# A change to a kernel

A Trainium2 kernel in Tile. Each change is traced through the code before it is run; then its result is given, and at the end why.

## The inputs

From the reference program:

~~~python
D_MODEL = 1024
BATCH = 1
SEQ = 1024
DEPTH = 1
DEC_BATCH = 8
DEC_SEQ = 8
PAST_LEN = 2048
PAGE_SIZE = 128
HEAD_DIM = 64
HEADS_PER_GROUP = 4
ATTN_GROUPS = ((128, 1), (512, 4), (2048, 16))
N_HEADS = HEADS_PER_GROUP * len(ATTN_GROUPS)
ATTN_WIDTH = N_HEADS * HEAD_DIM
ATTN_OUT_WIDTH = HEADS_PER_GROUP * HEAD_DIM
N_BUCKETS = 32
MAX_DISTANCE = 2048
QUERY_BLOCK = 128
POOL_WINDOWS = (2, 4, 8, 16)
POOL_WIDTH = D_MODEL // 2
POOL_GROUP_WIDTH = POOL_WIDTH // len(POOL_WINDOWS)
POOL_STATE = max(POOL_WINDOWS) - 1
D_FF = ((8 * D_MODEL // 3 + 127) // 128) * 128
EPS = 1e-6
IN_WIDTH = 3 * ATTN_WIDTH + POOL_WIDTH + 2 * D_MODEL
IN_SPLITS = (ATTN_WIDTH, 2 * ATTN_WIDTH, 3 * ATTN_WIDTH,
             3 * ATTN_WIDTH + POOL_WIDTH, 3 * ATTN_WIDTH + POOL_WIDTH + D_MODEL)
kernel_name = "hybrid_dilated_attn_pool_macaron_step"
_drawn_inputs = setup_inputs
def setup_inputs(seed: int = 0) -> dict:
    key = jax.random.key(seed)
    ks = jax.random.split(key, 24)
    f32 = jnp.float32
    def nrm(k, shape, s=1.0):
        return jax.random.normal(k, shape, f32) * s
    def gain(k, shape):
        return 1.0 + 0.05 * jax.random.normal(k, shape, f32)
    win_len = [min(win, PAST_LEN) for win, _ in ATTN_GROUPS]
    return {
        "x_prompt": nrm(ks[0], (BATCH, SEQ, D_MODEL)),
        "x_sample": nrm(ks[1], (DEC_BATCH, DEC_SEQ, D_MODEL)),
        "cache_kv_w128": nrm(ks[2], (DEPTH, DEC_BATCH, win_len[0], 2, HEADS_PER_GROUP, HEAD_DIM)),
        "cache_kv_w512": nrm(ks[3], (DEPTH, DEC_BATCH, win_len[1], 2, HEADS_PER_GROUP, HEAD_DIM)),
        "cache_kv_w2048": nrm(ks[4], (DEPTH, DEC_BATCH, win_len[2], 2, HEADS_PER_GROUP, HEAD_DIM)),
        "state_pool": nrm(ks[5], (DEPTH, DEC_BATCH, POOL_STATE, POOL_WIDTH)),
        "rel_bias_table": nrm(ks[6], (N_BUCKETS, N_HEADS), 0.5),
        "norm_ffn1": gain(ks[7], (DEPTH, D_MODEL)),
        "ffn1_w_up": nrm(ks[8], (DEPTH, D_MODEL, 2 * D_FF), D_MODEL ** -0.5),
        "ffn1_w_down": nrm(ks[9], (DEPTH, D_FF, D_MODEL), D_FF ** -0.5),
        "norm_mix": gain(ks[10], (DEPTH, D_MODEL)),
        "w_in": nrm(ks[11], (DEPTH, D_MODEL, IN_WIDTH), D_MODEL ** -0.5),
        "q_norm": gain(ks[12], (DEPTH, N_HEADS, HEAD_DIM)),
        "k_norm": gain(ks[13], (DEPTH, N_HEADS, HEAD_DIM)),
        "pool_w_group": nrm(ks[14], (DEPTH, len(POOL_WINDOWS), POOL_GROUP_WIDTH, POOL_GROUP_WIDTH),
                            POOL_GROUP_WIDTH ** -0.5),
        "pool_scale": gain(ks[15], (DEPTH, POOL_WIDTH)),
        "w_attn_branch": nrm(ks[16], (DEPTH, ATTN_OUT_WIDTH, D_MODEL), ATTN_OUT_WIDTH ** -0.5),
        "w_pool_branch": nrm(ks[17], (DEPTH, POOL_WIDTH, D_MODEL), POOL_WIDTH ** -0.5),
        "w_out": nrm(ks[18], (DEPTH, D_MODEL, D_MODEL), D_MODEL ** -0.5),
        "norm_ffn2": gain(ks[19], (DEPTH, D_MODEL)),
        "ffn2_w_up": nrm(ks[20], (DEPTH, D_MODEL, 2 * D_FF), D_MODEL ** -0.5),
        "ffn2_w_down": nrm(ks[21], (DEPTH, D_FF, D_MODEL), D_FF ** -0.5),
    }
def setup_inputs(seed=0):
    import zlib
    import numpy as np
    out = dict(_drawn_inputs(seed))
    spreads = {}
    factors = {'q_norm': 8.0, 'pool_scale': 2.679, 'norm_ffn2': 3.138}
    for name, (base, spread) in spreads.items():
        noise = np.random.default_rng([zlib.crc32(name.encode()), seed]).standard_normal(out[name].shape)
        drawn = base * np.exp(spread * noise) if base else spread * noise
        out[name] = __import__('jax').numpy.asarray(drawn.astype(out[name].dtype))
    for name, factor in factors.items():
        out[name] = (out[name] * factor).astype(out[name].dtype)
    return out
~~~

## The kernel

This version passes the check below. Parts that the changes do not touch are left out, as marked.

~~~python
import heapq
import math
from contextlib import ExitStack
import numpy as np
import concourse.bass as bass
import concourse.tile as tile
from concourse import mybir
from concourse.masks import make_identity
from concourse._compat import with_exitstack
F32 = mybir.dt.float32
F32R = mybir.dt.float32r
I32 = mybir.dt.int32
AF = mybir.ActivationFunctionType
ALU = mybir.AluOpType
AX = mybir.AxisListType
PSUM = bass.MemoryType.PSUM
DRAM = bass.MemoryType.DRAM
P = 128
D = 1024
KD = D // P
TP = 1024
B = 8
Q = 8
NS = B * Q
T = TP + NS
DFF = 2816
CH = ((0, 360), (360, 360), (720, 368))
AW = 768
OFF_U = 3 * AW
OFF_GA = OFF_U + 512
OFF_GB = OFF_GA + D
EPS = 1e-6
NEG = -1e30
WIN = (128, 512, 2048)
DIL = (1, 4, 16)
KEEP = (128, 512, 1024)
NCLS = (1, 4, 8)
# ... lines 38 to 44 stand in the diff
    oh = np.zeros((33, 4 * BL), np.float32)
    def bucket(d):
        ratio = np.log(np.maximum(d, 1).astype(np.float32) / np.float32(16))
        large = 16 + (ratio / np.float32(math.log(2048 / 16)) * 16).astype(np.int32)
        return np.where(d < 16, d, np.minimum(large, 31))
    for a in range(4):
        g = min(a, 2)
        bk = bucket(DIL[g] * np.arange(129, dtype=np.int32))
        for i in range(BL):
            if a == 3:
                j = (127 - i) // 2 if i % 2 else -1
            elif i < 384:
                j = 255 - i
            else:
                lag = (i - 384) // 8 - (i - 384) % 8
                j = lag // DIL[g] if lag % DIL[g] == 0 else -1
            oh[bk[j] if 0 <= j <= 128 else 32, a * BL + i] = 1.0
    return oh
class Interleaver:
    def __init__(self):
        self.clock, self.heap, self.n, self.due = 0.0, [], 0, 0.0
    def spawn(self, gen, delay=0.0):
        self.due = self.clock
        job = [gen, False, 0]
        if delay:
            self._push(job, delay)
        else:
            self._step(job)
        return job
    def _push(self, job, dt):
        self.n += 1
        job[2] = self.n
# ... lines 77 to 82 left out
    def advance(self, us):
        self.clock += us
        while self.heap and self.heap[0][0] <= self.clock:
            due, n, job = heapq.heappop(self.heap)
            if job[2] == n:
                self.due = due
                self._step(job)
                self.due = self.clock
    def finish(self, job):
        self.due = self.clock
        while job is not None and not job[1]:
            self._step(job)
@with_exitstack
# ... lines 96 to 102 stand in the diff
    kvp = [o.rearrange("a b w t h d -> (a b w) t (h d)") for o in (kvp0, kvp1, kvp2)]
    kvs = [o.rearrange("a b w t h d -> (a b) w (t h d)") for o in (kvs0, kvs1, kvs2)]
    xp, xs = x_prompt[0], x_sample.rearrange("b q d -> (b q) d")
    yp, ys = y_prompt[0], y_sample.rearrange("b q d -> (b q) d")
# ... lines 107 to 113 stand in the diff
    ps = ctx.enter_context(tc.tile_pool(name="ps", bufs=4, space=PSUM))
    dr = ctx.enter_context(tc.tile_pool(name="dr", bufs=1, space=DRAM))
    def psa():
        return ps.tile([P, 512], F32, tag="a", name="psa")
    def psb():
        return ps.tile([P, 512], F32, tag="b", name="psb")
    def tmp():
# ... lines 121 to 128 stand in the diff
    for i, gn in enumerate((norm_ffn1, norm_mix, norm_ffn2)):
# ... lines 130 to 136 stand in the diff
    V.memset(neg, NEG)
    h_hi = hp.tile([P, KD, T], F32R, name="h_hi")
    h_lo = hp.tile([P, KD, T], F32R, name="h_lo")
    x_scr = dr.tile([P, KD, T], F32, name="x_scr")
    y_scr = dr.tile([4, P, T], F32, name="y_scr")
    t_scr = dr.tile([2 * KD, P, T], F32, name="t_scr")
    u_scr = dr.tile([TP, 3, UW], F32, name="u_scr")
    q_scr = dr.tile([3, NS, 256], F32, name="q_scr")
    kv_scr = dr.tile([2, 3, NS, 256], F32, name="kv_scr")
    p_scr = dr.tile([NS, 512], F32, name="p_scr")
    o_scr = dr.tile([B * 4 * Q, 64], F32, name="o_scr")
    a_scr = dr.tile([P, 2, T], F32, name="a_scr")
    b_scr = dr.tile([3, NS, 4, 192], F32, name="b_scr")
    f_scr = dr.tile([4, 4, BL], F32, name="f_scr")
    last_load = [None]
    def load(out, in_):
        last_load[0] = nc.sync.dma_start(out=out, in_=in_)
    def pinned_dma(out, in_):
        tc.keep_in_program_order(G.dma_start(out=out, in_=in_))
    copies = []
    for g, w in enumerate(WIN):
        n = (w - 8) * 512
        for b in range(B):
            src, dst = caches[g], kvs[g]
# ... lines 161 to 168 left out
    def some_copies(n):
        for _ in range(min(n, len(copies))):
            o, i = copies.pop()
            with tc.issue_after(last_load[0].ins):
                nc.sync.dma_start(out=o, in_=i)
# ... lines 174 to 192 stand in the diff
                for r in range(0, src.shape[0], 512):
                    m = min(src.shape[0] - r, 512) // P
                    raw = wp.tile([P, 4, 256], F32, tag="wr", name="wr", bufs=3)[:, :m]
# ... lines 196 to 205 stand in the diff
        return w
    def mm3(out, pairs, us=0.0):
        n = len(pairs)
        for i, (lh, ll, rh, rl) in enumerate(pairs):
            if i and us:
                il.advance(us)
            PE.matmul(out, lh, rh, start=i == 0, stop=False)
            PE.matmul(out, lh, rl, start=False, stop=False)
            PE.matmul(out, ll, rh, start=False, stop=i == n - 1)
    def proj(w, half, c, hi, lo, ks=(0, KD)):
        if hi is h_hi:
# ... lines 217 to 224 stand in the diff
    clock_after = [0.0]
    def go():
        us, clock_after[0] = clock_after[0], 0.0
        il.advance(us)
    def rsqrt(v, y, t):
        V.tensor_scalar(out=t.bitcast(I32), in0=v.bitcast(I32), scalar1=1, scalar2=None,
                        op0=ALU.logical_shift_right)
        V.tensor_scalar(out=y.bitcast(I32), in0=t.bitcast(I32), scalar1=-1, scalar2=0x5f3759df,
                        op0=ALU.mult, op1=ALU.add)
        for _ in range(3):
# ... lines 235 to 237 left out
    def norm(xt, c, gi):
        c0, n = CH[c]
        accs = []
        for eng, ks in ((V, (0, 1, 2, 3, 4)), (G, (5, 6, 7))):
            acc = tmp()[:, :n]
            S.activation(acc, xt[:, ks[0], c0:c0 + n], AF.Square)
            for k in ks[1:]:
                sq = tmp()[:, :n]
                S.activation(sq, xt[:, k, c0:c0 + n], AF.Square)
                eng.tensor_tensor(out=acc, in0=acc, in1=sq, op=ALU.add)
            accs.append(acc)
        V.tensor_tensor(out=accs[0], in0=accs[0], in1=accs[1], op=ALU.add)
        yield 5.5
        pieces = [(0, P), (P, P), (2 * P, n - 2 * P)]
        o = psb()
        for i, (a, m) in enumerate(pieces):
            PE.matmul(o[:, i:i + 1], accs[0][:, n - P:n] if m < P else accs[0][:, a:a + P],
                      ones[:, 0:1], start=True, stop=True)
        st = tmp_pool[0].tile([P, 3, 3], F32, tag="nst", name="nst", bufs=2)
        V.tensor_scalar(out=st[:, 0], in0=o[:, 0:3], scalar1=1.0 / D, scalar2=EPS, op0=ALU.mult,
                        op1=ALU.add)
        rsqrt(st[:, 0], st[:, 1], st[:, 2])
        dg = tmp()[:, :n]
        for i, (a, m) in enumerate(pieces):
            V.tensor_scalar(out=dg[:, a:a + m], in0=ident[:, P - m:], scalar1=st[:, 1, i:i + 1],
                            scalar2=None, op0=ALU.mult)
        yield 5
        normed(xt, c, gi, dg)
    def normed(xt, c, gi, dg):
        c0, n = CH[c]
        r = psb()[:, :n]
        PE.matmul(r, ones, dg, start=True, stop=True)
# ... lines 270 to 277 left out
    def ffn(xt, w_up, w_down, ncopy, hook):
        fctx = ExitStack()
        fp = fctx.enter_context(tc.tile_pool(name="fp", bufs=1, side="right"))
# ... lines 281 to 283 left out
                r = fp.tile([P, D], F32, tag="dr", name="dr", bufs=2)
# ... lines 285 to 289 left out
                    ph = fp.tile([P, 256], F32R, tag="dh", name="dh", bufs=8)
# ... lines 291 to 311 left out
        def gate(w, f, c):
            o = proj(w, f, c, h_hi, h_lo)
            t = tmp()[:, :CH[c][1]]
            S.activation(t, o, AF.Silu)
            go()
            return t
        def up(w, f, c, t, hh, hl):
            c0, n = CH[c]
            o = proj(w, f, c, h_hi, h_lo)
            V.tensor_tensor(out=t, in0=t, in1=o, op=ALU.mult)
            split(hh[:, f, c0:c0 + n], hl[:, f, c0:c0 + n], t)
# ... lines 323 to 344 stand in the diff
                        up(wu, f, c, sil[f, c], hh, hl)
            prev = (j, hh, hl)
        down(*prev, True)
        fctx.close()
    ntile = 9
    xctx = ExitStack()
    xpool = xctx.enter_context(tc.tile_pool(name="xpool", bufs=1))
    xt = xpool.tile([P, KD, T], F32, name="xt")
    tmp_pool[0] = xctx.enter_context(tc.tile_pool(name="tp", bufs=1))
# ... lines 354 to 357 left out
    def biases():
        V.memset(tb[32:33, :], NEG)
        G.dma_start(out=tb[0:32, :], in_=rel_bias_table)
        G.dma_start(out=oh, in_=onehots)
        for g in range(4):
            o = psb()[0:4, :BL]
            hs = 4 * min(g, 2)
            PE.matmul(o, tb[:, hs:hs + 4], oh[:, g * BL:(g + 1) * BL], start=True, stop=True)
            fr = bp.tile([4, BL], F32, tag="fr", name="fr", bufs=3)
            V.tensor_copy(fr, o)
            G.dma_start(out=f_scr[g], in_=fr)
    ictx = ExitStack()
    ip = ictx.enter_context(tc.tile_pool(name="ip", bufs=1, side="right"))
    st = ip.tile([P, 3, ntile], F32, name="ist")
    V.memset(st, 1.0)
    xns = []
    for t in range(ntile):
        rows = P if t < 8 else NS
        xn = ip.tile([P, D], F32, tag="xn", name="xn", bufs=7)
        load(xn[:rows], xp[t * P:(t + 1) * P, :] if t < 8 else xs)
        xns.append(xn)
    for c, (c0, n) in enumerate(CH):
        tiles = range(3 * c, 3 * c + 3)
        for t in tiles:
            rows = P if t < 8 else NS
            sq = ip.tile([P, D], F32, tag="sq", name="sq", bufs=1)
# ... lines 384 to 398 left out
        V.tensor_scalar(out=st[:, 0, ts], in0=st[:, 0, ts], scalar1=1.0 / D, scalar2=EPS,
                        op0=ALU.mult, op1=ALU.add)
# ... lines 401 to 414 left out
    def fbias(g, off, ap):
        return bass.AP(tensor=f_scr.tensor, offset=f_scr.offset + g * 4 * BL + off, ap=ap)
    for g in range(3):
        G.dma_start(out=b_scr[g][:, :, P:], in_=neg.unsqueeze(1).to_broadcast([NS, 4, NS]))
# ... lines 419 to 428 left out
        c0, n = CH[c]
        G.dma_start(out=x_scr[:, :, c0:c0 + n], in_=xt[:, :, c0:c0 + n])
# ... lines 431 to 437 left out
    qp = qctx.enter_context(tc.tile_pool(name="qp", bufs=2, side="right"))
    def xq():
        return qp.tile([P, 512], F32, tag="xq", name="xq", bufs=3)
# ... lines 441 to 448 left out
    for i in range(15):
        G.memset(rc[:, i:i + 1], 1.0 / (i + 1))
    pinned_dma(out=wgr, in_=pool_w_group[0].rearrange("g c d -> c g d"))
    for t in ups + pa:
        G.memset(t[:, :16], 0.0)
# ... lines 454 to 463 stand in the diff
            if np_ < n:
                S.activation(uss[gi][:, :, 15:23], o[:, np_:n].rearrange("p (b q) -> p b q", q=Q),
                             AF.Copy)
            go()
    xctx.close()
    sctx = ExitStack()
    sp = sctx.enter_context(tc.tile_pool(name="sp", bufs=1))
    s_new = sp.tile([NS, 3, 4, NS], F32, name="s_new")
    sc = [sp.tile([P, NS * 4], F32, name=f"sc{g}") for g in range(3)]
    def pooling():
        o = psb()
        for gi in range(4):
            PE.transpose(out=o[:, gi * 120:(gi + 1) * 120], in_=stn[:, gi * P:(gi + 1) * P],
                         identity=ident[:120, :120])
        for gi in range(4):
# ... lines 479 to 481 left out
        for gi in range(4):
# ... lines 483 to 491 left out
        G.dma_start(out=pool_p[0, 0], in_=tpp)
        G.dma_start(out=p_scr, in_=tps)
        G.dma_start(out=pool_s[0, :, 7:15, :], in_=p_scr.rearrange("(b q) d -> b q d", q=Q))
        yield 5
        for gi in range(4):
# ... lines 497 to 514 left out
            V.scalar_tensor_tensor(out=d[:, TP:].rearrange("p (b q) -> p b q", q=Q),
                                   in0=curs[:, :, 15:], scalar=1.0 / w, in1=uss[gi][:, :, 15:],
                                   op0=ALU.mult, op1=ALU.subtract)
            yield 9
            for c0, n in CH:
                o = psb()[:, :n]
                PE.matmul(o, wgr[:, gi, :], d[:, c0:c0 + n], start=True, stop=True)
# ... lines 522 to 545 stand in the diff
        if g == 1:
# ... lines 547 to 559 stand in the diff
            G.dma_start(out=kvs[g][:, WIN[g] - Q:WIN[g], kind * 256:(kind + 1) * 256],
                        in_=kv_scr[kind, g].rearrange("(b q) d -> b q d", q=Q))
            return
        if g == 0 and t < 7 or g == 1 and t % 2 == 0:
            return
        dst = kvp[g][:, kind, :]
        if g == 0:
            G.dma_start(out=dst, in_=tl)
        elif g == 1:
            G.dma_start(out=dst[t // 2:t // 2 + 509:4], in_=tl)
        else:
            G.dma_start(out=token_rows(dst, 2, t), in_=tl)
    def qkv(g, gp, follow):
# ... lines 573 to 621 stand in the diff
        for i, t in enumerate(tiles):
# ... lines 623 to 698 stand in the diff
            else:
                kt = (t,)
            nk = len(kt) * P
            k0 = kt[0] * P
            s = ap.tile([P, 4, nk], F32, tag="s", name="s")
            us = ap.tile([P, UW], F32, tag="us", name="us")
            os_ = [psb()[:, :2 * nk] for _ in range(2)]
            for a in range(2):
                for i in range(2):
                    r = slice(64 * i, 64 * i + 64)
# ... lines 709 to 716 stand in the diff
            for h in range(4):
                S.activation(s[:, h, :], s[:, h, :], AF.Exp, bias=us[:, 256 + h:257 + h],
                             accum_out=us[:, 260 + h:261 + h])
            return kt, s, us
        def weights(kt, s, us):
            pts = []
            for i in range(len(kt)):
                o = psb()
                for h in range(4):
                    PE.transpose(out=o[:, h * P:(h + 1) * P], in_=s[:, h, i * P:(i + 1) * P],
                                 identity=ident)
# ... lines 728 to 732 left out
                pts.append(pt)
            return pts
        def values(t, kt, us, pts):
            o = psb()[:, :256]
            for h in range(4):
                for i, k in enumerate(kt):
# ... lines 739 to 745 stand in the diff
            if t < 8:
                il.clock += 0.0017 * 1000 * len(cur[0]) / 2
            yield 2.0
            if prev is not None:
                pts = weights(*prev)
                il.clock += 0.5 * len(prev[0])
# ... lines 752 to 755 left out
    q_ready = [False] * 3
    def sample_scores():
# ... lines 758 to 764 left out
        loaded = []
        for g in (2, 1, 0):
            while not q_ready[g]:
                yield 3
            for b in range(B):
                kt = None
                for q0 in range(0, Q, 2):
# ... lines 772 to 786 stand in the diff
            multiply(*step)
    def cview(g, b, r, nr, kind):
        off = (b * WIN[g] + r) * 512 + kind * 256
        return bass.AP(tensor=caches[g].tensor, offset=caches[g].offset + off,
                       ap=[[DIL[g] * 512, P], [512, nr], [1, 256]])
    def combine(cp):
# ... lines 793 to 799 stand in the diff
            V.tensor_reduce(out=nm, in_=rt[:, :, 256:260].rearrange("p g h -> p h g"),
                            axis=AX.X, op=ALU.min)
            V.tensor_tensor(out=e, in0=nm.unsqueeze(1).to_broadcast([P, 3, 4]),
                            in1=rt[:, :, 256:260], op=ALU.subtract)
            S.activation(e, e, AF.Exp)
            V.tensor_tensor(out=w, in0=e, in1=rt[:, :, 260:264], op=ALU.mult)
# ... lines 806 to 818 left out
            prev = o
            yield 3
        yield 3
        combined(cp, 7, prev)
# ... lines 823 to 829 stand in the diff
    def sample():
        sm = ExitStack()
        pt_p = sm.enter_context(tc.tile_pool(name="pt_p", bufs=1))
        pz = [pt_p.tile([P, B, NCLS[g], Q, 4], F32, name=f"pz{g}") for g in range(3)]
        pn = pt_p.tile([NS, 3, B * 32], F32, name="pn")
        G.memset(pz[1], 0.0)
        G.memset(pz[2], 0.0)
        with tc.tile_pool(name="s2", bufs=1, side="right") as s2:
# ... lines 838 to 885 left out
        with tc.tile_pool(name="s3", bufs=1, side="right") as s3:
# ... lines 887 to 892 left out
                    vt = s3.tile([P, 4, 256], F32, tag="vt", name="vt", bufs=VAHEAD + 1)
# ... lines 894 to 925 left out
            on = s3.tile([NS, 256], F32, name="on")
            load(on, o_scr.rearrange("(t h) d -> t (h d)", h=4))
            yield 8
            tr = psb()[:, :2 * NS]
            for i in range(2):
                PE.transpose(out=tr[:, i * NS:(i + 1) * NS], in_=on[:, i * P:(i + 1) * P],
                             identity=ident[:NS, :NS])
            av = s3.tile([P, 2, NS], F32, name="av8")
            S.activation(av, tr.rearrange("p (a x) -> p a x", a=2), AF.Copy)
            G.dma_start(out=a_scr[:, :, TP:], in_=av)
# ... lines 936 to 949 stand in the diff
    pctx.close()
    gb_p = ctx_b.enter_context(tc.tile_pool(name="gb_p", bufs=1))
    actx = ExitStack()
    ap = actx.enter_context(tc.tile_pool(name="ap", bufs=2, side="right"))
    s1ctx = ExitStack()
    s1 = s1ctx.enter_context(tc.tile_pool(name="s1", bufs=2, side="right"))
# ... lines 956 to 978 left out
        for c0, n in CH:
# ... lines 980 to 1003 left out
        sl = slice(i * 256, (i + 1) * 256)
# ... lines 1005 to 1054 left out
    tmp_pool[0] = ctx.enter_context(tc.tile_pool(name="tp2", bufs=1, side="right"))
    xpool = ctx.enter_context(tc.tile_pool(name="xpool2", bufs=1))
    xt = xpool.tile([P, KD, T], F32, name="xt")
    for c0, n in CH:
        load(xt[:, :, c0:c0 + n], x_scr[:, :, c0:c0 + n])
    def out_proj(w, f, d, c):
        c0, n = CH[c]
        o = proj(w, f, c, h_hi, h_lo)
        xd = xt[:, d, c0:c0 + n]
        V.scalar_tensor_tensor(out=xd, in0=o, scalar=0.5, in1=xd, op0=ALU.mult, op1=ALU.add)
        go()
    for i in range(2):
        w = taken()
        for f in range(2):
            for c in range(3):
                if f == 0 and c == 1:
                    fetch(w_out[0][:, (i + 1) * 256:(i + 2) * 256])
                out_proj(w, f, 2 * i + f, c)
    fetch(w_out[0][:, 768:1024])
    wos = [taken(), taken()]
    pend = [None, None, None]
    for c in range(3):
        for d in range(4, 8):
            out_proj(wos[d // 2 - 2], d % 2, d, c)
        pend[c] = il.spawn(norm(xt, c, 2))
    norms[:] = pend
    outs = []
    out_p = ctx.enter_context(tc.tile_pool(name="out_p", bufs=7))
    def emit_outs():
        while outs:
            c, d = outs.pop(0)
            lo = CH[c - 1][0] + CH[c - 1][1] if c else 0
            for t in range(ntile):
                rows = P if t < 8 else NS
# ... lines 1089 to 1112 left out
        "norm_ffn2", "ffn2_w_up", "ffn2_w_down"]
_OUTS = [((1, 1024, 1024), "float32"), ((8, 8, 1024), "float32"),
         ((1, 1, 128, 2, 4, 64), "float32"), ((1, 1, 512, 2, 4, 64), "float32"),
         ((1, 1, 1024, 2, 4, 64), "float32"), ((1, 1, 15, 512), "float32"),
         ((1, 8, 128, 2, 4, 64), "float32"), ((1, 8, 512, 2, 4, 64), "float32"),
# ... lines 1118 to 1125 stand in the diff
    nc = bacc.Bacc("TRN2", target_bir_lowering=False, num_devices=1,
                   dynamic_dma_scratch_size=4096)
    arrays, args = {}, []
    for name, a in [(n, np.ascontiguousarray(inputs[n])) for n in _INS] + _constants():
        arrays[f"in_{name}_dram"] = a
        args.append(nc.dram_tensor(f"in_{name}_dram", a.shape, mybir.dt.from_np(a.dtype),
                                   kind="ExternalInput").ap())
    for i, (shape, dtype) in enumerate(_OUTS):
        args.append(nc.dram_tensor(f"out_{i}_dram", shape, mybir.dt.from_np(np.dtype(dtype)),
                                   kind="ExternalOutput").ap())
# ... lines 1136 to 1139 left out
~~~

## The check

Each version is built for the chip and then run in the instruction-level simulator with its race detector on. The run must end, and the outputs must be finite and agree with the reference within bounds. A version can fail by a data race, a semaphore race, a deadlock, NaN or inf, wrong values, a read of memory that it has not written, or a refusal by the build. The simulator fills memory that was never written with NaN and refuses most reads of bytes that still belong to an earlier tile. Tile gives a tile its slot at its first write; tiles of one tag take their slots in the order in which the code first writes them, while other ready work may be reordered; a deadlock over slots is found when the kernel is built. The race detector takes semaphore waits and drains, with what follows from them, as order. Queue order serves between TensorE's matmuls and transposes, except in the row-tile case below; on another engine it does not order a compute instruction's write after an earlier compute instruction's read, whatever the distance. It also counts as data races, when nothing orders them, two engines on one PSUM bank and 32-partition quadrant, reads included; two matmuls from different row tiles of one tiling mode into one bank and quadrant; and two Pool instructions in which different Q7 cores both read or both write the same 16 partitions, the cores being counted from each operand's start partition. A wait on an engine's compute instruction covers its earlier compute instructions. Most reads of SBUF or PSUM bytes last written under another tensor's name are refused, padding included.

## Change 1, to the kernel above

~~~diff
--- before.py
+++ after.py
@@ -38,7 +38,7 @@
 BL = 448
 UW = 264
 SPACE = 2.7
-FD = (4, 3)
+FD = (4, 3, 3, 2)
 CDELAY = 12
 VAHEAD, VSPACE = 5, 1.0
 def _bias_onehots():
@@ -96,7 +96,7 @@
 def body(ctx, tc, x_prompt, x_sample, c128, c512, c2048, state_pool, rel_bias_table,
          norm_ffn1, ffn1_w_up, ffn1_w_down, norm_mix, w_in, q_norm, k_norm, pool_w_group,
          pool_scale, w_attn_branch, w_pool_branch, w_out, norm_ffn2, ffn2_w_up, ffn2_w_down,
-         onehots, hmask, flipped, y_prompt, y_sample, kvp0, kvp1, kvp2, pool_p, kvs0, kvs1, kvs2, pool_s):
+         onehots, hmask, y_prompt, y_sample, kvp0, kvp1, kvp2, pool_p, kvs0, kvs1, kvs2, pool_s):
     nc = tc.nc
     V, S, G, PE = nc.vector, nc.scalar, nc.gpsimd, nc.tensor
     caches = [c.rearrange("a b w t h d -> (a b) w (t h d)") for c in (c128, c512, c2048)]
@@ -107,7 +107,7 @@
     wi = w_in[0]
     const = ctx.enter_context(tc.tile_pool(name="const", bufs=1))
     hp = ctx.enter_context(tc.tile_pool(name="hp", bufs=1))
-    wp = ctx.enter_context(tc.tile_pool(name="wp", bufs=2))
+    wp = ctx.enter_context(tc.tile_pool(name="wp", bufs=3))
     il = Interleaver()
     norms = [None, None, None]
     tmp_pool = [None]
@@ -121,8 +121,10 @@
         return tmp_pool[0].tile([P, 368], F32, tag="tmp", name="tmp", bufs=8)
     ident = const.tile([P, P], F32, name="ident")
     make_identity(nc, ident)
-    flip = const.tile([P, P], F32, name="flip")
-    G.dma_start(out=flip, in_=flipped)
+    halves = const.tile([P, 2], F32, name="halves")
+    V.memset(halves, 0.0)
+    for i in range(2):
+        V.memset(halves[64 * i:64 * i + 64, i:i + 1], 1.0)
     ones = const.tile([P, P], F32, name="ones")
     V.memset(ones, 1.0)
     gains = const.tile([P, 3, KD], F32, name="gains")
@@ -130,7 +132,7 @@
         G.dma_start(out=gains[:, i, :], in_=gn[0].rearrange("(k p) -> p k", p=P))
     psc = const.tile([P, 4], F32, name="psc")
     G.dma_start(out=psc, in_=pool_scale[0].rearrange("(k p) -> p k", p=P))
-    gq = const.tile([P, 2, 3], F32, name="gq")
+    gq = const.tile([P, 2, 2, 3], F32, name="gq")
     hm = const.tile([P, 4], F32, name="hm")
     G.dma_start(out=hm, in_=hmask)
     neg = const.tile([NS, NS], F32, name="neg")
@@ -174,19 +176,24 @@
     def split(hi, lo, src):
         S.activation(hi, src, AF.Copy)
         V.tensor_tensor(out=lo, in0=src, in1=hi.bitcast(F32), op=ALU.subtract)
-    def wunit(src, k, n):
-        wh = wp.tile([P, k, n], F32R, tag="wh", name="wh")
-        wl = wp.tile([P, k, n], F32R, tag="wl", name="wl")
-        hk = max(k // 2, 1)
-        for k0 in range(0, k, hk):
-            raw = wp.tile([P, hk, n], F32, tag="wr", name="wr", bufs=3)
-            load(raw, src[k0 * P:(k0 + hk) * P].rearrange("(k p) n -> p k n", p=P))
-            split(wh[:, k0:k0 + hk, :], wl[:, k0:k0 + hk, :], raw)
-        return wh, wl
+    def wtiles():
+        return [[wp.tile([P, KD, P], F32R, tag=x, name=x) for x in ("wh", "wl")] for _ in range(2)]
+    def wsplit(w, f, sl, raw):
+        split(w[f][0][:, sl, :], w[f][1][:, sl, :], raw[:, :, f * P:(f + 1) * P])
+    def wunit(src):
+        w = wtiles()
+        raws = []
+        for k0 in range(0, KD, 4):
+            raw = wp.tile([P, 4, 256], F32, tag="wr", name="wr", bufs=3)
+            load(raw, src[k0 * P:(k0 + 4) * P].rearrange("(k p) n -> p k n", p=P))
+            raws.append((raw, slice(k0, k0 + 4)))
+        for f in range(2):
+            for raw, sl in raws:
+                wsplit(w, f, sl, raw)
+        return w
     fetched = []
     def fetch(*srcs):
-        wh = wp.tile([P, KD, 256], F32R, tag="wh", name="wh")
-        wl = wp.tile([P, KD, 256], F32R, tag="wl", name="wl")
+        w = wtiles()
         def steps():
             raws, k = [], 0
             for src in srcs:
@@ -196,10 +203,11 @@
                     load(raw, src[r:r + m * P].rearrange("(k p) n -> p k n", p=P))
                     raws.append((raw, slice(k, k + m)))
                     k += m
-            for i, (raw, sl) in enumerate(raws):
-                yield FD[i]
-                split(wh[:, sl, :], wl[:, sl, :], raw)
-        fetched.append(((wh, wl), il.spawn(steps())))
+            for f in range(2):
+                for i, (raw, sl) in enumerate(raws):
+                    yield FD[2 * f + i]
+                    wsplit(w, f, sl, raw)
+        fetched.append((w, il.spawn(steps())))
     def taken():
         w, job = fetched.pop(0)
         il.finish(job)
@@ -217,8 +225,8 @@
             il.finish(norms[c])
         c0, n = CH[c]
         o = psa()[:, :n]
-        sl = slice(half * P, half * P + P)
-        mm3(o, [(w[0][:, k, sl], w[1][:, k, sl], hi[:, k, c0:c0 + n], lo[:, k, c0:c0 + n])
+        wh, wl = w[half]
+        mm3(o, [(wh[:, k, :], wl[:, k, :], hi[:, k, c0:c0 + n], lo[:, k, c0:c0 + n])
                 for k in range(*ks)], 0.462)
         clock_after[0] += 0.462
         return o
@@ -323,22 +331,20 @@
             go()
         prev = None
         for j in range(11):
-            wg = wunit(w_up[:, j * 256:(j + 1) * 256], KD, 256)
+            wg = wunit(w_up[:, j * 256:(j + 1) * 256])
             sil = {}
             if prev is not None:
                 for f in range(2):
                     for c in range(3):
                         sil[f, c] = gate(wg, f, c)
                 down(*prev, False)
-            wu = wunit(w_up[:, DFF + j * 256:DFF + (j + 1) * 256], KD, 256)
+            wu = wunit(w_up[:, DFF + j * 256:DFF + (j + 1) * 256])
             hh = fp.tile([P, 2, T], F32R, tag="hh", name="hh")
             hl = fp.tile([P, 2, T], F32R, tag="hl", name="hl")
             if prev is None:
-                for c in range(3):
-                    for f in range(2):
-                        sil[f, c] = gate(wg, f, c)
-                    for f in range(2):
-                        up(wu, f, c, sil[f, c], hh, hl)
+                for f in range(2):
+                    for c in range(3):
+                        up(wu, f, c, gate(wg, f, c), hh, hl)
             else:
                 for f in range(2):
                     for c in range(3):
@@ -454,10 +460,11 @@
     stn = xq()[:120, :]
     pinned_dma(out=stn, in_=state_pool[0].rearrange("b r c -> (b r) c"))
     pinned_dma(out=pool_s[0][:, 0:7, :], in_=state_pool[0][:, 8:15, :])
-    wus = [wunit(wi[:, OFF_U + i * 256:OFF_U + (i + 1) * 256], KD, 256) for i in range(2)]
-    for c in range(3):
-        c0, n = CH[c]
-        for gi in range(4):
+    wus = [wunit(wi[:, OFF_U:OFF_U + 256])]
+    for c, gi in [(c, gi) for i in range(2) for c in range(3) for gi in (2 * i, 2 * i + 1)]:
+            c0, n = CH[c]
+            if (c, gi) == (0, 1):
+                wus.append(wunit(wi[:, OFF_U + 256:OFF_U + 512]))
             o = proj(wus[gi // 2], gi % 2, c, h_hi, h_lo)
             np_ = min(n, TP - c0)
             S.activation(ups[gi][:, 16 + c0:16 + c0 + np_], o[:, :np_], AF.Copy)
@@ -522,24 +529,24 @@
                 y = pp.tile([P, 368], F32, tag="y", name="y", bufs=2)[:, :n]
                 S.activation(y, o, AF.Copy, scale=psc[:, gi:gi + 1])
                 G.dma_start(out=y_scr[gi, :, c0:c0 + n], in_=y)
-    def permute(g, dst, o, c):
+    def permute(g, dst, dst8, o, c, func=AF.Copy, scale=1.0):
         c0, n = CH[c]
         m = min(n, TP - c0)
         if g == 0:
-            S.activation(dst[:, c0:c0 + n], o, AF.Copy)
-            return
-        if g == 2:
-            S.activation(dst[:, :TP].rearrange("p (r i) -> p r i", r=8)[:, :, c0 // 8:(c0 + m) // 8],
-                         o[:, :m].rearrange("p (i r) -> p r i", r=8), AF.Copy)
+            S.activation(dst[:, c0:c0 + m], o[:, :m], func, scale=scale)
+        elif g == 2:
+            S.activation(dst.rearrange("p (r i) -> p r i", r=8)[:, :, c0 // 8:(c0 + m) // 8],
+                         o[:, :m].rearrange("p (i r) -> p r i", r=8), func, scale=scale)
         else:
-            dv = dst[:, :TP].rearrange("p (r f i) -> p r f i", r=4, f=2)
+            dv = dst.rearrange("p (r f i) -> p r f i", r=4, f=2)
             for hf in range(2):
                 a, b = max(c0, 512 * hf), min(c0 + m, 512 * hf + 512)
                 if a < b:
                     S.activation(dv[:, :, hf, (a - 512 * hf) // 4:(b - 512 * hf) // 4],
-                                 o[:, a - c0:b - c0].rearrange("p (i r) -> p r i", r=4), AF.Copy)
+                                 o[:, a - c0:b - c0].rearrange("p (i r) -> p r i", r=4), func,
+                                 scale=scale)
         if m < n:
-            S.activation(dst[:, TP:], o[:, m:n], AF.Copy)
+            S.activation(dst8, o[:, m:n], func, scale=scale)
     def token_rows(dst, g, t):
         if g == 0:
             return dst[t * P:(t + 1) * P]
@@ -547,13 +554,6 @@
             r = t // 2 + 512 * (t % 2)
             return dst[r:r + 509:4]
         return dst[t:t + 1017:8]
-    def reversed_rows(dst, g, t):
-        if g == 0:
-            return dst[(7 - t) * P:(8 - t) * P]
-        if g == 1:
-            r = 515 - 512 * (t % 2) - t // 2
-            return dst[r:r + 509:4]
-        return dst[7 - t:7 - t + 1017:8]
     def store_kv(g, t, kind, tl):
         if t == 8:
             G.dma_start(out=kv_scr[kind, g], in_=tl[:NS, :])
@@ -573,49 +573,52 @@
         qT = gp.tile([P, 2, TP], F32, name="qT")
         kT = gp.tile([P, 2, TP], F32, name="kT")
         vs = gp.tile([P, 8, 256], F32, name="vs")
-        jobs = []
+        rq = gp.tile([P, 36], F32, name="rq")
         qs = qp.tile([P, 2, NS], F32, tag="qs", name="qs", bufs=1)
         ks = qp.tile([P, 2, NS], F32, tag="ks", name="ks", bufs=1)
+        jobs = []
         for kind in range(3):
             c0 = kind * AW + g * 256
             w = taken()
-            raw = [rp.tile([P, T], F32, tag="raw", name="raw") for _ in range(2)]
-            gt = None
-            if kind < 2:
-                gt = qp.tile([P, 256], F32, tag="gt", name="gt", bufs=1)
-                src = (q_norm, k_norm)[kind]
-                G.dma_start(out=gt, in_=bass.AP(tensor=src.tensor, offset=src.offset + g * 256,
-                                                ap=[[0, P], [1, 256]]))
-                if kind == 0:
-                    V.tensor_scalar(out=gt, in0=gt, scalar1=0.125, scalar2=None, op0=ALU.mult)
+            raws, sqs = [], []
             for f in range(2):
+                if kind:
+                    raws.append(rp.tile([P, T], F32, tag="raw", name="raw"))
+                if kind < 2:
+                    sqs.append(rp.tile([P, T], F32, tag="raw", name="sqs"))
                 for c in range(3):
                     if f == 0 and c == 1:
                         fetch(wi[:, c0 + AW:c0 + AW + 256] if kind < 2 else follow)
                     o = proj(w, f, c, h_hi, h_lo)
-                    permute(g, raw[f], o, c)
+                    if kind == 0:
+                        permute(g, qT[:, f], qs[:, f], o, c, scale=gq[:, 0, f, g:g + 1])
+                    else:
+                        permute(g, raws[f][:, :TP], raws[f][:, TP:], o, c,
+                                scale=gq[:, 1, f, g:g + 1] if kind == 1 else 1.0)
+                    if kind < 2:
+                        permute(g, sqs[f][:, :TP], sqs[f][:, TP:], o, c, AF.Square)
                     go()
-            for u in range(5):
-                tiles = (2 * u, 2 * u + 1) if u < 4 else (8,)
-                jobs.append(il.spawn(
-                    values_of(g, tiles, raw, vs) if kind == 2 else
-                    qk_norm(g, kind, tiles, raw, gt, qT if kind == 0 else kT,
-                            qs if kind == 0 else ks), 1.5 + 2 * u))
-        def new_scores():
+            if kind == 0:
+                jobs.append(il.spawn(queries(g, sqs, rq, qs), 2))
+            elif kind == 1:
+                jobs.append(il.spawn(keys(g, raws, sqs, kT, ks), 2))
+            else:
+                jobs.append(il.spawn(values_of(g, raws, vs), 2))
+        def tail():
+            for job in jobs:
+                il.finish(job)
             for i in range(2):
                 o = psb()[:NS, :P]
                 r = slice(64 * i, 64 * i + 64)
                 for a in range(2):
                     PE.matmul(o[:, a * NS:(a + 1) * NS], qs[r, a, :], ks[r, a, :], start=True,
                               stop=True)
-                V.tensor_copy(s_new[:, g, i::2, :], o.rearrange("p (h k) -> p h k", h=2))
+                V.tensor_tensor(out=s_new[:, g, i::2, :], in0=o.rearrange("p (h k) -> p h k", h=2),
+                                in1=rq[:NS, 32 + i:36:2].unsqueeze(2).to_broadcast([NS, 2, NS]),
+                                op=ALU.mult)
             return
             yield
-        def tail():
-            for job in jobs:
-                il.finish(job)
-            yield from new_scores()
-        return qT, kT, vs, il.spawn(tail(), 11)
+        return qT, kT, vs, rq, il.spawn(tail(), 13)
     def token_major(raw, tiles):
         o = psb()
         rows = P if len(tiles) == 2 else NS
@@ -623,76 +626,89 @@
             for a in range(2):
                 PE.transpose(out=o[:rows, i * 256 + a * P:i * 256 + (a + 1) * P],
                              in_=raw[a][:, t * P:t * P + rows], identity=ident)
+        il.clock += 0.22 * len(tiles)
         return o[:rows, :len(tiles) * 256]
-    def values_of(g, tiles, raw, vs):
-        o = token_major(raw, tiles)
-        il.clock += 0.22 * len(tiles)
-        if len(tiles) == 1:
-            vt = xq()[:, :256]
-            S.activation(vt[:NS], o, AF.Copy)
-            store_kv(g, 8, 1, vt)
-            return
-        S.activation(vs[:, tiles[0]:tiles[0] + 2, :], o.rearrange("p (t f) -> p t f", f=256), AF.Copy)
-        for t in tiles:
-            store_kv(g, t, 1, vs[:, t, :])
-        return
-        yield
-    def qk_norm(g, kind, tiles, raw, gt, dst, dst8):
-        nt = len(tiles)
-        n = nt * 256
-        nh = nt * 4
-        o = token_major(raw, tiles)
-        rows = o.shape[0]
-        il.clock += 0.22 * nt
-        sq = xq()[:rows]
-        S.activation(sq[:, :n], o, AF.Square)
-        st = qp.tile([P, 3, 8], F32, tag="st", name="st", bufs=3)
-        v, y, t_ = st[:rows, 0, :nh], st[:rows, 1, :nh], st[:rows, 2, :nh]
-        V.tensor_reduce(out=v, in_=sq[:, :n].rearrange("p (h d) -> p h d", d=64), axis=AX.X,
-                        op=ALU.add)
-        V.tensor_scalar(out=v, in0=v, scalar1=1.0 / 64, scalar2=EPS, op0=ALU.mult, op1=ALU.add)
+    TILES = [(0, 1), (2, 3), (4, 5), (6, 7), (8,)]
+    def head_norms(sqs, y):
+        o = psb()
+        for t in range(9):
+            rows = P if t < 8 else NS
+            for f in range(2):
+                PE.matmul(o[:rows, 4 * t + 2 * f:4 * t + 2 * f + 2], sqs[f][:, t * P:t * P + rows],
+                          halves, start=True, stop=True)
+        il.clock += 2.2
+        st = qp.tile([P, 2, 36], F32, tag="st", name="st", bufs=2)
+        v, t_ = st[:, 0], st[:, 1]
+        G.memset(v[:, 32:], 1.0)
+        for rows, cols in ((P, slice(0, 32)), (NS, slice(32, 36))):
+            V.tensor_scalar(out=v[:rows, cols], in0=o[:rows, cols], scalar1=1.0 / 64, scalar2=EPS,
+                            op0=ALU.mult, op1=ALU.add)
         rsqrt(v, y, t_)
-        xn = xq()[:rows]
-        V.tensor_tensor(out=xn[:, :n].rearrange("p (h d) -> p h d", d=64),
-                        in0=o.rearrange("p (h d) -> p h d", d=64),
-                        in1=y.unsqueeze(2).to_broadcast([rows, nh, 64]), op=ALU.mult)
-        xv = xn[:, :n].rearrange("p (t f) -> p t f", f=256)
-        if kind == 1 or nt == 1:
-            G.tensor_tensor(out=xv, in0=xv, in1=gt[:rows].unsqueeze(1).to_broadcast([rows, nt, 256]),
-                            op=ALU.mult)
-        for i, t in enumerate(tiles):
-            if kind == 1:
+    def by_head(y, tiles, rows):
+        c = slice(4 * tiles[0], 4 * tiles[-1] + 4)
+        return y[:rows, c].unsqueeze(2).to_broadcast([rows, 4 * len(tiles), 64])
+    def queries(g, sqs, rq, qs):
+        head_norms(sqs, rq)
+        yield 5
+        o = psb()
+        for a in range(2):
+            PE.transpose(out=o[:NS, a * P:(a + 1) * P], in_=qs[:, a, :], identity=ident)
+        xn = xq()[:NS, :256]
+        V.tensor_tensor(out=xn.rearrange("p (h d) -> p h d", d=64),
+                        in0=o[:NS, :256].rearrange("p (h d) -> p h d", d=64),
+                        in1=by_head(rq, (8,), NS), op=ALU.mult)
+        G.dma_start(out=q_scr[g], in_=xn)
+        q_ready[g] = True
+    def keys(g, raws, sqs, kT, ks):
+        rk = qp.tile([P, 36], F32, tag="rk", name="rk", bufs=1)
+        head_norms(sqs, rk)
+        yield 4
+        pending = []
+        def back(tiles, xn):
+            nt, rows = len(tiles), xn.shape[0]
+            tr = psb()
+            for i in range(nt):
+                for a in range(2):
+                    PE.transpose(out=tr[:, (a * nt + i) * rows:(a * nt + i + 1) * rows],
+                                 in_=xn[:, i * 256 + a * P:i * 256 + (a + 1) * P],
+                                 identity=ident[:rows, :rows])
+            il.clock += 0.22 * nt
+            S.activation(kT[:, :, tiles[0] * P:(tiles[0] + 2) * P] if nt == 2 else ks,
+                         tr[:, :2 * nt * rows].rearrange("p (a x) -> p a x", a=2), AF.Copy)
+        for tiles in TILES:
+            o = token_major(raws, tiles)
+            rows, n = o.shape
+            xn = xq()[:rows, :n]
+            V.tensor_tensor(out=xn.rearrange("p (h d) -> p h d", d=64),
+                            in0=o.rearrange("p (h d) -> p h d", d=64),
+                            in1=by_head(rk, tiles, rows), op=ALU.mult)
+            for i, t in enumerate(tiles):
                 store_kv(g, t, 0, xn[:, i * 256:(i + 1) * 256])
-            elif t == 8:
-                G.dma_start(out=q_scr[g], in_=xn[:, 0:256])
-                q_ready[g] = True
-        yield 5.5
-        tr = psb()
-        for i in range(nt):
-            for hp_ in range(2):
-                x = xn[:, i * 256 + hp_ * P:i * 256 + (hp_ + 1) * P]
-                if nt == 1:
-                    PE.transpose(out=tr[:, hp_ * NS:(hp_ + 1) * NS], in_=x,
-                                 identity=ident[:NS, :NS])
-                else:
-                    PE.transpose(out=tr[:, (hp_ * nt + i) * P:(hp_ * nt + i + 1) * P], in_=x,
-                                 identity=flip if kind == 0 else ident)
-        il.clock += 0.22 * nt
-        if nt == 2 and kind == 0:
-            for a in range(2):
-                S.activation(dst[:, a, tiles[0] * P:(tiles[0] + 2) * P],
-                             tr[:, a * 256:(a + 1) * 256], AF.Copy, scale=gq[:, a, g:g + 1])
-        elif nt == 2:
-            S.activation(dst[:, :, tiles[0] * P:(tiles[0] + 2) * P],
-                         tr.rearrange("p (a x) -> p a x", a=2), AF.Copy)
-        else:
-            S.activation(dst8, tr[:, :2 * NS].rearrange("p (a x) -> p a x", a=2), AF.Copy)
+            pending.append((tiles, xn))
+            yield 1.8
+            if len(pending) > 1:
+                back(*pending.pop(0))
+        yield 1.2
+        back(*pending.pop(0))
+    def values_of(g, raws, vs):
+        for tiles in TILES:
+            o = token_major(raws, tiles)
+            if tiles == (8,):
+                vt = xq()[:NS, :256]
+                S.activation(vt, o, AF.Copy)
+                store_kv(g, 8, 1, vt)
+            else:
+                S.activation(vs[:, tiles[0]:tiles[0] + 2, :],
+                             o.rearrange("p (t f) -> p t f", f=256), AF.Copy)
+                for t in tiles:
+                    store_kv(g, t, 1, vs[:, t, :])
+            yield 1.8
     def attention(g, qkvs):
-        qT, kT, vs, job = qkvs
+        qT, kT, vs, rq, job = qkvs
         il.finish(job)
         nb = 256 if g < 2 else P
         bias = ap.tile([P, 4, nb], F32, tag="bias", name="bias", bufs=1)
-        G.dma_start(out=bias, in_=fbias(g if g < 2 else 3, 0, [[1, P], [BL, 4], [1, nb]]))
+        G.dma_start(out=bias, in_=fbias(g if g < 2 else 3, 127, [[-1, P], [BL, 4], [1, nb]]))
         def scores(t):
             if g == 0 and t > 0 or g == 1 and t % 2:
                 kt = (t - 1, t)
@@ -709,8 +725,11 @@
                     PE.matmul(os_[i][:, a * nk:(a + 1) * nk], qT[r, a, t * P:(t + 1) * P],
                               kT[r, a, k0:k0 + nk], start=True, stop=True)
             for i, o in enumerate(os_):
-                V.tensor_tensor(out=s[:, i::2, :], in0=o.rearrange("p (a k) -> p a k", a=2),
-                                in1=bias[:, i::2, nb - nk:], op=ALU.add)
+                for a in range(2):
+                    h = 2 * a + i
+                    V.scalar_tensor_tensor(out=s[:, h, :], in0=o[:, a * nk:(a + 1) * nk],
+                                           scalar=rq[:, 4 * t + h:4 * t + h + 1],
+                                           in1=bias[:, h, nb - nk:], op0=ALU.mult, op1=ALU.add)
             nm = us[:, 256:260]
             V.tensor_reduce(out=nm, in_=s, axis=AX.X, op=ALU.max)
             V.tensor_scalar(out=nm, in0=nm, scalar1=-1.0, scalar2=None, op0=ALU.mult)
@@ -739,7 +758,7 @@
                     PE.matmul(o[:, h * 64:(h + 1) * 64], pts[i][:, h * P:(h + 1) * P],
                               vs[:, k, h * 64:(h + 1) * 64], start=i == 0, stop=i == len(kt) - 1)
             S.activation(us[:, :256], o, AF.Copy)
-            G.dma_start(out=reversed_rows(u_scr[:, g, :], g, t), in_=us)
+            G.dma_start(out=token_rows(u_scr[:, g, :], g, t), in_=us)
         prev = None
         for t in range(9):
             cur = scores(t) if t < 8 else None
@@ -772,15 +791,15 @@
                     nr = min(NCLS[g], 2)
                     r0 = q0 % NCLS[g] if g else 0
                     if g or kt is None:
-                        kt = s1.tile([P, nr, 256], F32, tag="kt", name="kt", bufs=3)
+                        kt = s1.tile([P, nr, 256], F32, tag="kt", name="kt", bufs=4)
                         load(kt, cview(g, b, r0, nr, 0))
-                    qb = s1.tile([P, 2, 256], F32, tag="qb", name="qb", bufs=3)
+                    qb = s1.tile([P, 2, 256], F32, tag="qb", name="qb", bufs=4)
                     t0 = b * Q + q0
                     load(qb, bass.AP(tensor=q_scr.tensor,
                                      offset=q_scr.offset + (g * NS + t0) * 256,
                                      ap=[[0, P], [256, 2], [1, 256]]))
                     loaded.append((g, t0, kt, qb))
-                    if len(loaded) > 2:
+                    if len(loaded) > 3:
                         multiply(*loaded.pop(0))
                     yield -SPACE
         for step in loaded:
@@ -793,7 +812,7 @@
         for t in range(8):
             o = cp.tile([P, 256], F32, tag="co", name="co")
             rt = cp.tile([P, 3, UW], F32, tag="rt", name="rt")
-            load(rt, u_scr[(7 - t) * P:(8 - t) * P])
+            load(rt, u_scr[t * P:(t + 1) * P])
             st = cp.tile([P, 32], F32, tag="cst", name="cst")
             nm, e, den = st[:, 0:4], st[:, 4:16].rearrange("p (g h) -> p g h", g=3), st[:, 16:20]
             w = st[:, 20:32].rearrange("p (g h) -> p g h", g=3)
@@ -823,7 +842,7 @@
     def combined(cp, t, o):
         tr = psb()[:, :256]
         for i in range(2):
-            PE.transpose(out=tr[:, i * P:(i + 1) * P], in_=o[:, i * P:(i + 1) * P], identity=flip)
+            PE.transpose(out=tr[:, i * P:(i + 1) * P], in_=o[:, i * P:(i + 1) * P], identity=ident)
         av = cp.tile([P, 2, P], F32, tag="av", name="av")
         S.activation(av, tr.rearrange("p (a x) -> p a x", a=2), AF.Copy)
         G.dma_start(out=a_scr[:, :, t * P:(t + 1) * P], in_=av)
@@ -936,14 +955,14 @@
         sm.close()
     ctx_a, ctx_b = ExitStack(), ExitStack()
     rctx = ExitStack()
-    rp = rctx.enter_context(tc.tile_pool(name="rp", bufs=3))
+    rp = rctx.enter_context(tc.tile_pool(name="rp", bufs=4))
     ga_p = ctx_a.enter_context(tc.tile_pool(name="ga_p", bufs=1))
     pool_job = il.spawn(pooling(), 4)
-    for g in range(3):
-        pinned_dma(out=gq[:, :, g], in_=bass.AP(tensor=q_norm.tensor,
-                                                offset=q_norm.offset + g * 256,
-                                                ap=[[1, P], [P, 2]]))
-    V.tensor_scalar(out=gq, in0=gq, scalar1=0.125, scalar2=None, op0=ALU.mult)
+    for x, gn in enumerate((q_norm, k_norm)):
+        for g in range(3):
+            pinned_dma(out=gq[:, x, :, g], in_=bass.AP(tensor=gn.tensor, offset=gn.offset + g * 256,
+                                                       ap=[[1, P], [P, 2]]))
+    V.tensor_scalar(out=gq[:, 0], in0=gq[:, 0], scalar1=0.125, scalar2=None, op0=ALU.mult)
     fetch(wi[:, 512:768])
     kq = qkv(2, ga_p, wi[:, 256:512])
     il.finish(pool_job)
@@ -1118,8 +1137,7 @@
          ((1, 8, 2048, 2, 4, 64), "float32"), ((1, 8, 15, 512), "float32")]
 def _constants():
     hmask = (np.arange(P)[:, None] % 4 == np.arange(4)[None, :]).astype(np.float32)
-    return [("onehots", _bias_onehots()), ("hmask", hmask),
-            ("flipped", np.ascontiguousarray(np.eye(P, dtype=np.float32)[::-1]))]
+    return [("onehots", _bias_onehots()), ("hmask", hmask)]
 def kernel(**inputs):
     import concourse.bacc as bacc
     from concourse.bass_utils import run_bass_kernel_spmd
~~~

### Trace

1. Hunks in order.
- `FD` becomes `(4, 3, 3, 2)`: fetch delays.
- `body` drops `flipped`.
- `wp` goes from `bufs=2` to `bufs=3`.
- `flip` is replaced by `halves [P,2]`; `gq` becomes `[P,2,2,3]`.
- `wunit`, `fetch`: each 256-column unit is now two half tiles of tag `wh` and two of tag `wl`; `wr` stays at 3.
- `proj` reads `w[half]`.
- The FFN's first group and the `wus` loop are reordered.
- `permute` gains `dst8`, `func`, `scale`; `reversed_rows` goes.
- `qkv`: squares kept in `rp` (`raw`), statistics through `head_norms`, new `rq` and `rk`, tail delay 13.
- `queries`, `keys` and `values_of` replace the unit jobs.
- `attention`: bias with partition step -1, `rq` applied to scores, `token_rows` for the store.
- `kt`, `qb` go to 4 buffers; `combine` and `combined` are unflipped; `rp` goes to 4; gq loads cover k; the `flipped` constant goes.

2. `halves`: zero everywhere, then ones in partitions 0-63 column 0 and 64-127 column 1; both starts (0, 64) lie on quadrant boundaries. In `head_norms`, output `[rows,2]` at column 4t+2f sums heads 2f and 2f+1. The highest column is 4*8+2+2=36, within one bank. Each matmul is a complete group, so clearing written bits loses nothing.

3. Is any of `v` unwritten when `rsqrt` reads all 36 columns? Columns 0-31 are written on 128 partitions. Columns 32-35 get 1.0 on all partitions from `G.memset(v[:, 32:], 1.0)`, then rows 0-63 are replaced. Everything has been written before the read, and the PSUM reads stop at `o[:NS, 32:36]`, which t=8 wrote.

4. Arithmetic: `qT` holds q times gain times 0.125; the squares come from raw `o` with scale 1. The score is `o * rq[:, 4t+h] + bias` with h=2a+i, matching the head order of `os_[i]`. `s_new` uses `rq[:NS, 32+i:36:2]`, that is, heads i and i+2, which matches `i::2`. The queries of `q_scr` are scaled by `by_head(rq,(8,),NS)`, columns 32-35. For keys, the gain is applied first and `rk` second; the product is the same.

5. Bias: element 127-p+k. For p=0, k=255 it is 382, for p=127, k=0 it is 0, both below 448. With i=127-p+k, j=255-i=128+p-k: a key in the query's own slot of the second tile (k=128+p) gives j=0. For g=2, table 3, 127-i=p-k, taken when even. These are the same distances that the flipped form gave. `token_rows` on store and `u_scr[t*P:(t+1)*P]` on load agree. The negative step is on the DRAM side; the Trainium skill does not say that a DMA refuses it.

6. `rp`, 4 slots. Kind 0 writes two `sqs`; kind 1 writes raw, sq, raw, sq. The fifth tile is kind 1's raw[1]... correction: the fifth is the third tile of kind 1, whose slot comes from `sqs[0]` of kind 0, read by `head_norms` of `queries`. That reader needs none of the later tiles. Kind 2's two tiles take the slots of kind 1's squares, read by `keys`. No cycle appears. In `xq`, `keys` holds at most two tiles (`len(pending) > 1`) beside one `vt`, and there are three slots.

7. `qs` has one slot. The next group's first `permute` of the sample part may be traced near 10.6 us, before the old `tail` at 13. The old tail's matmuls need old `qs`, old `ks` and a `b` bank, none of which depends on the new `qs`, so the scheduler can run them first.

8. The weight slots. `wtiles` makes two tiles of tag `wh` per unit, and `wp` has 3. Before, one unit took one slot of 2, so two whole units could be live. Now 1.5 units can. Which loops need more than three halves at once?

9. FFN, j=0: wg0, wg1, wu0 fill slots 1-3; wu1 needs wg0's slot. The loop is now f outermost: `up(wu, f, c, gate(wg, f, c), hh, hl)`. With f=0 only wg0 and wu0 are read, after which wg0 is free and wu1 can be split. For j>0, the gates run f-outer and then the ups f-outer, so each half frees in order.

10. Pooling projections: the order is i=0 over all c, then i=1. The third slot holds wus[1][0]; wus[1][1] needs wus[0][0], last read at c=2, gi=0, before any read of wus[1]. This closes too; the reordered loop is what makes it fit.

11. Output projection, unchanged text: `wos = [taken(), taken()]`, then `for c in range(3): for d in range(4, 8): out_proj(wos[d // 2 - 2], d % 2, d, c)`. Both units come from `fetch(w_out...)`, hence from `wtiles`. The four halves are W00, W01, W10, W11. Column blocks d=4,5,6,7 read them in that order, and c=1 and c=2 read all four again.
- First writes of tag `wh` in order: W00, W01, W10 occupy the three slots once the i=1 unit has gone.
- W11's first write needs one of them released. W00's last read is (c=2, d=4), W01's (c=2, d=5), W10's (c=2, d=6).
- W11's first read is (c=0, d=7), traced before all of those.

12. Can the scheduler run (c=1, d=4) and (c=2, d=4) ahead of (c=0, d=7)? Each `proj` takes `o = psa()[:, :n]`, tag `a`. Tiles of one tag are first written in code order. The `a` tile of (0,7) is first written by its first matmul, which reads W11. The `a` tile of (1,4) cannot be first written before it, nor can that of (2,4). The loop is: W11 waits for W00's release; that waits for the matmuls of (2,4); those wait for the `a` tile of (0,7); that waits for W11. Four PSUM buffers do not help, as the order of first writes is what binds. Tag `wl` also has three slots.

13. Could W11 avoid the slot? `il.finish(job)` in `taken` traces its splits into `w[f][0]`, tiles of `wp` tag `wh`, so no. The left-out lines cannot release W00 earlier, as its reads are in the printed loop.

14. Remaining places: `kt`/`qb` with 4 buffers and `len(loaded) > 3` hold four pairs until the oldest is multiplied, which fits. `wp` shrinks: 2 tags * 3 * 4 KiB = 24 KiB against 32 KiB, while `wr` stays at 12 KiB; `rp` grows by one tile of 1088*4 = 4352 bytes. The full total cannot be formed from the printed lines.

15. Weighing: the arithmetic, the statistics and the reordered loops hold. The output projection needs four live half tiles from three slots, on every schedule, and the build's slot allocation meets this before any value is computed. The forecast is a deadlock over slots, found when the kernel is built.

Verdict before the run: it deadlocks (chance of passing: 4 in 100).

### Result

The version deadlocked.

~~~text
DeadlockException: Deadlock detected!
Tile dr_16862 (needed by I-16863, InstDMACopy from kernel.py::155) is waiting for a slot of tag 'dr' (without tag= or offset=, a tile's tag is its name) of pool 'fp' (bufs=2); all of that tag's slots are held by dr_16268, dr_16270.
Tile dh_16274 (needed by I-16276, InstActivation from kernel.py::177) is waiting for a slot of tag 'dh' (without tag= or offset=, a tile's tag is its name) of pool 'fp' (bufs=8); all of that tag's slots are held by dh_15680, dh_15684, dh_15688, dh_15692, dh_15696, dh_15700, dh_15704, dh_15708.
Tile wr_15083 (needed by I-15084, InstDMACopy from kernel.py::155) is waiting for a slot of tag 'wr' (without tag= or offset=, a tile's tag is its name) of pool 'wp' (bufs=3); all of that tag's slots are held by wr_14568, wr_14570, wr_15081.
Tile wh_14566 (needed by I-14576, InstActivation from kernel.py::177) is waiting for a slot of tag 'wh' (without tag= or offset=, a tile's tag is its name) of pool 'wp' (bufs=3); all of that tag's slots are held by wh_14418, wh_14420, wh_14564.
If the tiles on a line above must be live at the same time, raise bufs= for their tag or give some of them another tag.
  line 1154, in kernel: with tile.TileContext(nc, schedule_with_timeline_sim=True) as tc:
~~~

## Trying a fix

Steps 11 and 12 found it. In the message wh_14418, wh_14420 and wh_14564 are W00, W01 and W10, holding all three slots of `wh`; wh_14566 is W11, whose split I-14576 waits. The `wr`, `dh` and `dr` lines likely only queue behind it.

~~~diff
--- before.py
+++ after.py
@@ -1093,8 +1093,9 @@
     wos = [taken(), taken()]
     pend = [None, None, None]
-    for c in range(3):
-        for d in range(4, 8):
+    for d in range(4, 8):
+        for c in range(3):
             out_proj(wos[d // 2 - 2], d % 2, d, c)
-        pend[c] = il.spawn(norm(xt, c, 2))
+            if d == 7:
+                pend[c] = il.spawn(norm(xt, c, 2))
     norms[:] = pend
     outs = []
~~~

With `d` outermost, W00 is read last at (c=2, d=4), three column blocks before W11's first read, so W11 can take its slot; `wl` closes alike. Each norm still follows its chunk's last projection. The three norms now start closer together, but each keeps about one `tmp` tile across a yield, against eight slots. Total space and left-out lines remain the risk, as does a value or race fault that the deadlock hid. Chance of passing: 82 in 100.

The patched version was refused by the build.

~~~text
ValueError: I-8715: neuron-cc cannot compile the DMA traced at kernel.py:711. Its source access pattern on f_scr_103 is [[-1, 128], [448, 4], [1, 128]] ([step, count] in elements, after Bass reshaped it to match the other side), starting at element 5503. Dim 0 has a step of -1, and only a later dim may step backwards through DRAM. Issue one DMA for each step of dim 0, or copy in forward order and reorder afterwards (a matmul with a flipped identity reverses the partitions of finite values).
  line 1157, in kernel: r = run_bass_kernel_spmd(nc, [arrays], core_ids=[0])
~~~

### A second try, on top of the first

The deadlock is gone, so the first cause held; the build now reaches a second fault that it hid. The message names `f_scr` with steps [[-1, 128], [448, 4], [1, 128]] from element 5503. That is 3 * 4 * 448 + 127, so it is table 3 at offset 127: the bias load of `attention` for g=2, where `nb` is 128. The change set it off by replacing [1, P] from offset 0 with [-1, P] from 127, and dim 0 of a DRAM pattern may not step backwards. The same line serves g=1 and g=0. The repair tried here delivers element 127-p+k to partition p by forward steps. With the table copied once per partition at pitch 4*BL, a partition step of 4*BL-1 from element 127 reads exactly that. A flipped identity would also do, but would bring back the constant the change dropped.

~~~diff
--- before.py
+++ after.py
@@ -151,4 +151,5 @@
     b_scr = dr.tile([3, NS, 4, 192], F32, name="b_scr")
     f_scr = dr.tile([4, 4, BL], F32, name="f_scr")
+    k_scr = dr.tile([3, P, 4, BL], F32, name="k_scr")
     last_load = [None]
     def load(out, in_):
@@ -709,5 +710,8 @@
         nb = 256 if g < 2 else P
         bias = ap.tile([P, 4, nb], F32, tag="bias", name="bias", bufs=1)
-        G.dma_start(out=bias, in_=fbias(g if g < 2 else 3, 127, [[-1, P], [BL, 4], [1, nb]]))
+        G.dma_start(out=k_scr[g], in_=fbias(g if g < 2 else 3, 0, [[0, P], [BL, 4], [1, BL]]))
+        G.dma_start(out=bias, in_=bass.AP(tensor=k_scr.tensor,
+                                          offset=k_scr.offset + g * P * 4 * BL + 127,
+                                          ap=[[4 * BL - 1, P], [BL, 4], [1, nb]]))
         def scores(t):
             if g == 0 and t > 0 or g == 1 and t % 2:
~~~

Every step is now forward or zero. Partition p reads from p*1792 + 127-p, inside its own copied row, since 127+255 is below 448. `q_scr` is already read with a zero step, and Tile orders the second DMA after the first. The copy needs no SBUF slot. The risks are the new DRAM-to-DRAM broadcast being refused and a value, race or space fault in the large change that two earlier refusals hid. Chance of passing: 77 in 100.

The patched version passed the check.

The pass confirms that the deadlock and the one refusal are both cured, though the patched version was not run on a chip. The new loop order frees W00 before W11 is first read, and the bias values stay the same. The patch keeps the change and its three slots. It starts the first two norms with two and one projections of this loop still to come, where there were eight and four, and adds a DRAM copy per group that the bias load waits for. No printed place needs the same mending.

## Why change 1 failed

The deciding rule, that tiles of one tag are first written in code order, is the check's stated rule. Before the change a whole unit took one of two slots, so the same output loop could hold both of its units.

The second fault has its own rule, which the build's message gives. Dim 0 of a DRAM source pattern may not step backwards; only a later dim may. The earlier kernel loaded the bias with a forward partition step and reversed the queries instead.

On a chip. The build stops while the instructions are being ordered, so no program exists and nothing reaches a chip.

The trace in hindsight. The forecast of a slot deadlock was right, and steps 11 and 12 decided it. Step 2 gives 36 as the highest column, but that is the end of the range; the columns are 0 to 35, still within one bank. The correction in step 6 was needless, since the third tile of kind 1 is `raws[1]`. Step 7 rests on an assumption about what the scheduler runs first, and step 14 leaves the space total open. The patched version leaves the orders of steps 9 and 10 alone and passes, which supports both closures. Step 5 had the bias distances right but took the negative partition step as allowed because it lies on the DRAM side; the build refused exactly that, once the deadlock no longer hid it.

To carry over. When tiles are cut into separately slotted parts and the tag holds fewer parts than before, count the parts each consuming loop reads in turn, also in loops the change leaves untouched. If the waiting part's first read precedes the last read of every slot holder and one PSUM tag orders those reads, the slots deadlock. Check as well that dim 0 of no DRAM source pattern steps backwards, a step of zero being allowed: a build that stops at the deadlock says nothing of it.
